# `LEAD` raised from 1 to 2 in the row-sum kernel

A Trainium2 kernel in Tile, reviewed for correctness before it was run.

## The reference

~~~python
import numpy as np
def setup_inputs():
    batch, seq, dim = 32, 512, 1024
    return {
        "x": np.random.randn(batch, seq, dim).astype(np.float32),
    }
def reference(x: np.ndarray) -> np.ndarray:
    return np.sum(x, axis=-1).astype(np.float32)
import numpy as _np_drawn
_drawn = setup_inputs
def setup_inputs():
    _np_drawn.random.seed(54002051)
    return _drawn()
~~~

## The kernel before

This version passed the check below.

~~~python
import concourse.bass as bass
import concourse.tile as tile
from concourse import bass_utils, mybir
F32 = mybir.dt.float32
ADD = mybir.AluOpType.add
COPY = mybir.ActivationFunctionType.Copy
X = mybir.AxisListType.X
BLOCKS = (32, 48, 48)
LEAD = 1
G = 16
BUFS = 3
ACT_ROWS = 7
CUT = 544
CUTS = (0, 9, 13, 15)
EARLY = 2
def row_sums(nc, x: bass.AP, out: bass.AP):
    P = nc.NUM_PARTITIONS
    x_flat = x.flatten_outer_dims()
    R, D = x_flat.shape
    C = R // P
    assert R % P == 0 and C == sum(BLOCKS) and all(n % G == 0 for n in BLOCKS)
    out_flat = out.rearrange("a (b c) -> (a b c)", c=1)
    def block(r0, n):
        x_b = x_flat[r0 : r0 + P * n].rearrange("(p c) d -> p (c d)", p=P)
        out_b = out_flat[r0 : r0 + P * n].rearrange("(p c) -> p c", p=P)
        return x_b, out_b
    def sbuf(name, n):
        return nc.alloc_sbuf_tensor(name, [P, n], F32)
    n_groups = C // G
    groups, stores = [], []
    r0 = 0
    for k, n in enumerate(BLOCKS):
        x_b, out_b = block(r0, n)
        res = sbuf(f"res{k}", n)
        for c in range(0, n, G):
            groups.append((x_b, res, c))
        stores.append((out_b, res, n))
        r0 += P * n
    x_z, res_z, c_z = groups[-1]
    xt = [sbuf(f"xt{i}", G * D) for i in range(BUFS)]
    tail = sbuf("tail", D + 16)
    pairs = [sbuf(f"pairs{i}", D // 2) for i in range(3)]
    names = [f"slot{i}" for i in range(BUFS)] + ["first", "piece0", "piece1", "piece2", "tail0"]
    names += ["tail1", "vec", "act", "early0", "early1", "early2", "store"]
    sems = {n: nc.alloc_semaphore(n) for n in names}
    slots = [sems[f"slot{i}"] for i in range(BUFS)]
    vec, act = sems["vec"], sems["act"]
    numbers = [s.num for s in sems.values()]
    assert numbers == list(range(numbers[0], numbers[0] + len(numbers)))
    count = {"vec": 0, "act": 0}
    def rows_dve(t, j, n, res, c):
        nc.vector.tensor_reduce(
            out=res[:, c : c + n],
            in_=t[:, j * D : (j + n) * D].rearrange("p (j d) -> p j d", d=D),
            axis=X,
            op=ADD,
        ).then_inc(vec, 1)
        count["vec"] += 1
    def rows_act(t, j, n, res, c):
        for i in range(n):
            v = t[:, (j + i) * D : (j + i + 1) * D]
            nc.scalar.activation(
                out=v, in_=v, func=COPY, accum_out=res[:, c + i : c + i + 1]
            ).then_inc(act, 1)
            count["act"] += 1
    def pairs_dve(t, a, b, acc, pairs):
        h = (a + b) // 2
        nc.vector.tensor_tensor_reduce(
            out=pairs[:, 0 : h - a], in0=t[:, a:h], in1=t[:, h:b], scale=1.0, scalar=0.0,
            op0=ADD, op1=ADD, accum_out=acc,
        ).then_inc(vec, 1)
        count["vec"] += 1
    last = xt[(n_groups - 1) % BUFS]
    x_0 = groups[0][0]
    loads = [(0, xt[0][:, 0:D], x_0[:, 0:D], sems["first"])]
    loads.append((0, xt[0][:, D : G * D], x_0[:, D : G * D], slots[0]))
    full = {0: 16}
    for b in range(1, n_groups - 1):
        x_b, _, c = groups[b]
        loads.append((b, xt[b % BUFS][:, :], x_b[:, c * D : (c + G) * D], slots[b % BUFS]))
        full[b] = (full[b - BUFS] if b >= BUFS else 0) + 16
    for k, (i, j) in enumerate(zip(CUTS, CUTS[1:])):
        src = x_z[:, (c_z + i) * D : (c_z + j) * D]
        loads.append((n_groups - 1, last[:, i * D : j * D], src, sems[f"piece{k}"]))
    for k, (i, j, gap) in enumerate(((0, CUT, 0), (CUT, D, 16))):
        e = (c_z + G - 1) * D
        src = x_z[:, e + i : e + j]
        loads.append((0, tail[:, i + gap : j + gap], src, sems[f"tail{k}"]))
    freed = {}
    nc.vector.memset(tail[:, CUT + 15 : CUT + 16], 0.0).then_inc(vec, 1)
    count["vec"] += 1
    nc.vector.wait_ge(sems["first"], 16)
    rows_dve(xt[0], 0, LEAD, groups[0][1], 0)
    for b, (_, res, c) in enumerate(groups[:-1]):
        j = LEAD if b == 0 else 0
        a = ACT_ROWS if b == n_groups - 2 else 0
        nc.vector.wait_ge(slots[b % BUFS], full[b])
        rows_dve(xt[b % BUFS], j, G - a - j, res, c + j)
        freed[b] = count["vec"]
    body_vec = count["vec"]
    for k in range(2):
        i, j = CUTS[k], CUTS[k + 1]
        nc.vector.wait_ge(sems[f"piece{k}"], 16)
        rows_dve(last, i, (j - i) // 2, res_z, c_z + i)
    nc.vector.wait_ge(sems["piece2"], 16)
    pairs_dve(last, (G - 3) * D, (G - 2) * D, res_z[:, c_z + G - 3 : c_z + G - 2], pairs[2])
    early_vec = count["vec"] - 1
    nc.vector.wait_ge(sems["tail0"], 16)
    pairs_dve(tail, 0, CUT, tail[:, CUT + 14 : CUT + 15], pairs[0])
    nc.vector.wait_ge(sems["tail1"], 16)
    nc.vector.wait_ge(vec, count["vec"])
    pairs_dve(tail, CUT + 14, D + 16, res_z[:, c_z + G - 1 : c_z + G], pairs[1])
    b = n_groups - 2
    _, res, c = groups[b]
    nc.scalar.wait_ge(slots[b % BUFS], full[b])
    rows_act(xt[b % BUFS], G - ACT_ROWS, ACT_ROWS, res, c + G - ACT_ROWS)
    body_act = count["act"]
    for k in range(2):
        i, j = CUTS[k], CUTS[k + 1]
        h = (j - i) // 2
        nc.scalar.wait_ge(sems[f"piece{k}"], 16)
        rows_act(last, i + h, j - i - h, res_z, c_z + i + h)
    nc.scalar.wait_ge(sems["piece2"], 16)
    rows_act(last, G - 2, 1, res_z, c_z + G - 2)
    for b, dst, src, s in loads:
        if b >= BUFS:
            nc.sync.wait_ge(vec, freed[b - BUFS])
        nc.sync.dma_start(out=dst, in_=src).then_inc(s, 16)
    nc.sync.wait_ge(sems["piece2"], 16)
    nc.sync.wait_ge(vec, body_vec)
    nc.sync.wait_ge(act, body_act)
    for k, (out_b, res, n) in enumerate(stores):
        m = n - G if k == len(stores) - 1 else n
        nc.sync.dma_start(out=out_b[:, 0:m], in_=res[:, 0:m]).then_inc(sems[f"early{k}"], 16)
    out_z = stores[-1][0]
    nc.sync.wait_ge(vec, count["vec"])
    nc.sync.wait_ge(act, count["act"])
    nc.sync.dma_start(out=out_z[:, c_z : c_z + G], in_=res_z[:, c_z : c_z + G]).then_inc(sems["store"], 16)
    for k in range(len(stores)):
        nc.sync.wait_ge(sems[f"early{k}"], 16)
    nc.sync.sem_clear(range(numbers[0], sems["store"].num))
    nc.sync.wait_ge(sems["store"], 16).then_inc(sems["store"], -16)
def tile_reduce_tiled_1024_kernel(tc: tile.TileContext, x: bass.AP, out: bass.AP):
    tc.close()
    tc.compile()
    nc = tc.nc
    row_sums(nc, x, out)
    sp = mybir.EngineType.SP
    fn = nc.m.functions[0]
    entry, body = None, None
    for blk in fn.blocks:
        ops = [i for i in blk.instructions if i.engine == sp]
        if entry is None:
            entry = blk
        elif any(i.opcode == "DMACopy" for i in ops):
            body = blk
            break
    code = list(body.instructions)
    loads = [i for i in code if i.engine == sp and i.opcode == "DMACopy"][:EARLY]
    for load in loads:
        assert not load.sync_info.on_wait
        code.remove(load)
    body.instructions = code
    code = list(entry.instructions)
    at = next(k for k, i in enumerate(code) if i.engine == sp and i.opcode == "Drain")
    code[at:at] = loads
    entry.instructions = code
_INS = ['x']
_OUTS = [((32, 512), 'float32')]
def kernel(**inputs):
    import numpy as _np
    import concourse.bacc as _bacc
    import concourse.tile as _tile
    from concourse import mybir as _mybir
    from concourse.bass_utils import run_bass_kernel_spmd as _run
    nc = _bacc.Bacc("TRN2", target_bir_lowering=False, num_devices=1)
    arrays, args = {}, []
    for name in _INS:
        a = _np.ascontiguousarray(inputs[name])
        if a.dtype.kind in "iu":
            a = a.astype(_np.int64)
        arrays[f"in_{name}_dram"] = a
        args.append(nc.dram_tensor(f"in_{name}_dram", a.shape, _mybir.dt.from_np(a.dtype), kind="ExternalInput").ap())
    for i, (shape, dtype) in enumerate(_OUTS):
        dt = _mybir.dt.from_np(_np.dtype(dtype))
        args.append(nc.dram_tensor(f"out_{i}_dram", shape, dt, kind="ExternalOutput").ap())
    with _tile.TileContext(nc) as tc:
        tile_reduce_tiled_1024_kernel(tc, *args)
    r = _run(nc, [arrays], core_ids=[0])
    got = tuple(r.results[0][f"out_{i}_dram"] for i in range(len(_OUTS)))
    return got[0]
~~~

## The change

The kernel sums each 1024-wide row of a [32, 512, 1024] tensor, streaming groups of 16 rows per partition through three SBUF slots. VectorE does most of the row sums and ScalarE shares the end of the stream. The change makes the opening VectorE reduction cover two rows of group 0 instead of one, so more work is done while the rest of the group is still arriving. The remaining reduction of group 0 then starts at row 2 and covers 14 rows.

~~~diff
--- before.py
+++ after.py
@@ -5,9 +5,9 @@
 ADD = mybir.AluOpType.add
 COPY = mybir.ActivationFunctionType.Copy
 X = mybir.AxisListType.X
 BLOCKS = (32, 48, 48)
-LEAD = 1
+LEAD = 2
 G = 16
 BUFS = 3
 ACT_ROWS = 7
 CUT = 544
~~~

## The check

The check is the build for the chip, then a run in the instruction-level simulator with its race detector on. The run must end, and the outputs must be finite and agree with the reference within bounds. The ways it can end:

A. it passes
B. a data race: two accesses to the same memory (SBUF, PSUM or DRAM) that nothing orders
C. a semaphore race: a wait that different increments can meet, or an increment or clear that is not ordered with a wait and can change what the wait sees
D. deadlock or hang: instructions wait on each other for ever, whether the build finds the cycle, the simulator stops, or the run times out
E. NaN or inf turns up in an output or on the way
F. wrong values: finite, but they differ from the reference by more than the check allows
G. a read of memory that was never written or still holds another tile's data, or an access out of bounds
H. the build refuses the kernel: no space, an operand or instruction that the hardware rules do not allow, or a check of the builder such as low-precision accumulation
I. the chip stops the program with an error

## The review, before the run

The only edit is `LEAD = 2`, so the first question is which lines follow `LEAD` and which do not.

**Uses of `LEAD`.** It appears in `rows_dve(xt[0], 0, LEAD, groups[0][1], 0)` and in `j = LEAD if b == 0 else 0`. Together these partition the work correctly: rows 0 and 1 in the first reduction, rows 2 to 15 in the second. Each column of `res0` is written once.

**The loads of group 0.** These do not use `LEAD`. The first is `(0, xt[0][:, 0:D], x_0[:, 0:D], sems["first"])`, which brings row 0 only. The second is `xt[0][:, D : G * D]` on `slots[0]`, which brings rows 1 to 15.

**The opening reduction.** It runs after `nc.vector.wait_ge(sems["first"], 16)` and nothing else. With `LEAD` at 2 it reads `t[:, 0 : 2 * D]`, elements 0 to 2047 of each partition. Elements 0 to 1023 are ordered by `first`. Elements 1024 to 2047 are written by the second DMA, whose completion is signalled only on `slots[0]`.

VectorE waits for `slots[0]` only on the next trip, at `nc.vector.wait_ge(slots[b % BUFS], full[b])`, after the reduction has been issued. No other semaphore orders the two. Both DMAs are issued by SP with no wait between them, and both are hoisted into the entry block. The Trainium skill's page on DMA says that DMAs of one queue are not ordered in completion and that only the full semaphore count shows the data has landed. Even in-order completion would not help, since row 1 belongs to the later transfer.

**Timing.** The first load moves 128 x 4 KiB, or 512 KiB. The second moves 7.5 MiB and is in flight when `first` reaches 16. The read overlaps an outstanding write to the same bytes. Row 1 of `xt[0]` has never held data before, so a simulator that lands data late would also give NaN in column 1 of `res0`. The unordered access is the root fault, and the race detector is aimed at exactly this pair.

**Checked and found safe.**
- `vec` counts do not move: memset 1, lead 2, group 0 brings 3, groups 1 to 6 bring 4 to 9. `freed[0]` is 3, `freed[4]` is 7, and `body_vec` is 9.
- Slot reuse: the load of group 3 into `xt[0]` waits for `vec >= 3`, after both reductions of group 0. `slots[0]` reaches 16, 32 and 48 for groups 0, 3 and 6, matching `full`.
- Group 6 is split into rows 0 to 8 on VectorE and 9 to 15 on ScalarE. No later load overwrites `xt[0]`.
- The last group goes to `xt[1]` behind `freed[4]`. `CUTS` gives 4+5, 2+2 and 1+1 rows, and the tail gives row 15.
- The tail gap word is cleared by the memset, and `wait_ge(vec, count["vec"])` covers the accumulator read by the last pair reduction.
- The early stores wait for `body_vec` and `body_act`, and the last one for the final `vec` and `act` counts. Semaphore clears follow the waits.
- The hoisted loads carry no wait, so `assert not load.sync_info.on_wait` holds.
- SBUF is unchanged at about 203 KiB per partition. The two-row access pattern has the same form as the wider ones.
- Numerics are unchanged once the data is present.

The place deserving least trust is the two-row read behind `first`. It would be safe if the first load covered `0 : LEAD * D` and the second began at `LEAD * D`, or if the reduction also waited on `slots[0]`.

Chances: A 2%, B 80%, C 1%, D 1%, E 8%, F 2%, G 5%, H 1%, I 0%.

Forecast: B

## The result

The version read memory that it had not written, or went out of bounds.

~~~text
RuntimeError: Attempt to read data for sbuf tensor xt0 (id: 9) accessed memory that's partially uninitialized
~~~

## The repair

A later version passed the same check. Against the failing version:

~~~diff
--- before.py
+++ after.py
@@ -72,8 +72,8 @@
         count["vec"] += 1
     last = xt[(n_groups - 1) % BUFS]
     x_0 = groups[0][0]
-    loads = [(0, xt[0][:, 0:D], x_0[:, 0:D], sems["first"])]
-    loads.append((0, xt[0][:, D : G * D], x_0[:, D : G * D], slots[0]))
+    loads = [(0, xt[0][:, 0 : LEAD * D], x_0[:, 0 : LEAD * D], sems["first"])]
+    loads.append((0, xt[0][:, LEAD * D : G * D], x_0[:, LEAD * D : G * D], slots[0]))
     full = {0: 16}
     for b in range(1, n_groups - 1):
         x_b, _, c = groups[b]
~~~

## Why

**The fault.** With `LEAD = 2`, the line `rows_dve(xt[0], 0, LEAD, groups[0][1], 0)` reads `t[:, j * D : (j + n) * D]` with `j` 0 and `n` 2. That is elements 0 to 2047 of each partition of `xt[0]`. The only load wait ahead of it is `nc.vector.wait_ge(sems["first"], 16)`.

The load that raises `first` did not follow the constant. It is `loads = [(0, xt[0][:, 0:D], x_0[:, 0:D], sems["first"])]`, which writes elements 0 to 1023. Elements 1024 to 2047 belong to the second load, `xt[0][:, D : G * D]`, whose completion is counted on `slots[0]`. VectorE waits for `slots[0]` only inside the loop, after the opening reduction has been issued.

**How the message comes about.** The first load moves 128 x 4 KiB, which is 512 KiB. The second moves 15 such rows, 7.5 MiB. When `first` reaches 16, VectorE starts the two-row reduction. Row 0 has been written, and at least part of row 1 has not. `xt[0]` had no earlier contents, because this is its first use. The read therefore covers written and unwritten bytes together, which fits the words "partially uninitialized" and the name `xt0`.

The message names the tensor and not the instruction, but the code leaves only this read. The other reduction of group 0 waits for `slots[0]`, and the later users of `xt[0]`, groups 3 and 6, wait for `full[b]`. By then every element of the tensor has been written. With `LEAD = 1` the same wait covered exactly the row that was read, and that version passed.

The missing order is also a race between a read and an outstanding write. The check ended on the uninitialised read, so that was the first failure it reported.

**The repair.** Both changed lines are needed.
- The first load becomes `xt[0][:, 0 : LEAD * D]`, so `first` now counts the landing of both rows that the opening reduction reads.
- The second load becomes `xt[0][:, LEAD * D : G * D]`. If it had kept its start at `D`, row 1 would be written a second time with nothing ordering that write against the reduction. If it alone had changed, row 1 of group 0 would never be loaded.

This is a cure and does not merely quiet the checker: every byte that the opening reduction reads is now covered by the semaphore it waits on. The repaired version passed the same check. Adding a wait on `slots[0]` to the one on `first` before the opening reduction would also order the read, but it would give up the early start (not run).

**Lines with no part in it.** The split in `j = LEAD if b == 0 else 0` already followed the constant. The `vec` counts, slot reuse, piece and tail loads, stores, semaphore clears and the move of the first two loads into the entry block are the same before and after the repair.

**Not settled.** The output does not show how much of row 1 had landed when the read came. It also does not show whether the race detector would have reported the pair had the run gone on.

## On a chip

It would very likely do harm: the opening reduction could sum stale SBUF bytes for row 1 and store a wrong value in column 1 of `res0`, for every partition whose row had not landed. This rests on the code and on the Trainium skill's DMA page, which says that only the full semaphore count shows that data has landed; no chip run is shown.

## The review in hindsight

The review found the cause: the two-row read waits only on `first`, while row 1 arrives under `slots[0]`. The repair is the first of the two that it proposed. It chose B, and the result was G.

The step that went wrong is the forecast drawn from "The unordered access is the root fault, and the race detector is aimed at exactly this pair." The first half of that sentence stands. The forecast assumed, without checking, that the race detector would speak before the check on unwritten memory.

The review already held the facts for the other choice. It wrote that "Row 1 of `xt[0]` has never held data before" and that the second load is 7.5 MiB "in flight when `first` reaches 16". A read at that moment, on the first use of a slot, meets bytes that nothing has written. Had the same unordered read fallen on a reused slot, there would have been older data in it. The review drew only NaN from this point and gave G 5%.

One small slip: it placed the `slots[0]` wait "on the next trip". The opening reduction stands before the loop, and the wait is in the loop's first trip, with `b` 0.

## What to carry to other kernels

When a constant sets how much a consumer reads, check that the load behind the semaphore it waits on covers the same range, and that the next load starts where that range ends. A literal extent such as `0:D` beside a constant that used to equal one row is the place to look.

When a read runs ahead of its load, ask whether the buffer has been written before. On its first use the simulator can stop on unwritten memory first, even though the underlying fault is a missing order.
